# A change to a kernel

A Trainium2 kernel in raw Bass. Each change is traced through the code before it is run; then its result is given, and at the end why.

## The inputs

From the reference program:

~~~python
D_MODEL = 1024
BATCH = 1
SEQ = 128
DEPTH = 1
DEC_BATCH = 1
DEC_SEQ = 256
PAST_LEN = 128
GRID_W = 64
N_HEADS = 8
Q_LORA = 512
KV_LORA = 256
QK_NOPE = 64
QK_ROPE = 32
V_HEAD = 64
QK_HEAD = QK_NOPE + QK_ROPE
ATTN_SCALE = QK_HEAD ** -0.5
ROPE_BASE = 10000.0
Q_BLOCK = 128
FN_GROUPS = 4
FN_GROUP_W = 128
FN_WIDTH = FN_GROUPS * FN_GROUP_W
N_GROUPS = 4
EXPERTS_PER_GROUP = 4
N_EXPERTS = N_GROUPS * EXPERTS_PER_GROUP
TOP_K_EXPERTS = 2
D_EXPERT = 512
EPS = 1e-6
IN_WIDTH = Q_LORA + KV_LORA + QK_ROPE + FN_WIDTH + 2 * D_MODEL
IN_OFFSETS = (Q_LORA, Q_LORA + KV_LORA, Q_LORA + KV_LORA + QK_ROPE, Q_LORA + KV_LORA + QK_ROPE + FN_WIDTH, Q_LORA + KV_LORA + QK_ROPE + FN_WIDTH + D_MODEL)
kernel_name = "hybrid_mla_fnet_hmoe_diffusion_step"
~~~

The reference program's inputs, by name, type and shape:

~~~text
x_prompt: float32 [1, 128, 1024]
x_sample: float32 [1, 256, 1024]
cache_ckv: float32 [1, 1, 128, 256]
cache_kpe: float32 [1, 1, 128, 32]
c: float32 [1, 1024]
c_ctx: float32 [1024]
w_mod: float32 [1, 1024, 6144]
b_mod: float32 [1, 6144]
norm1_g: float32 [1, 1024]
w_in: float32 [1, 1024, 3360]
q_a_norm_g: float32 [1, 512]
w_q_b: float32 [1, 512, 768]
kv_a_norm_g: float32 [1, 256]
w_kv_b: float32 [1, 256, 1024]
q_norm_g: float32 [1, 96]
k_norm_g: float32 [1, 96]
w_attn_o: float32 [1, 512, 1024]
w_fnet: float32 [1, 512, 1024]
w_out: float32 [1, 1024, 1024]
norm2_g: float32 [1, 1024]
w_router_group: float32 [1, 1024, 4]
b_router_group: float32 [1, 4]
w_router_expert: float32 [1, 1024, 16]
b_router_expert: float32 [1, 16]
w_exp_gate: float32 [1, 16, 1024, 512]
w_exp_up: float32 [1, 16, 1024, 512]
w_exp_down: float32 [1, 16, 512, 1024]
~~~

## The kernel

This version passes the check below. Parts that the changes do not touch are left out, as marked.

~~~python
from contextlib import ExitStack
import numpy as np
import concourse.bass as bass
from concourse import mybir
F32 = mybir.dt.float32
I32 = mybir.dt.int32
ALU = mybir.AluOpType
ACT = mybir.ActivationFunctionType
AX = mybir.AxisListType
P = 128
D = 1024
KC = D // P
NT = 3
NTOK = NT * P
Q_LORA, KV_LORA, ROPE, NOPE, VH, H = 512, 256, 32, 64, 64, 8
QKH = NOPE + ROPE
FNW, FG = 512, 4
TOKW = Q_LORA + KV_LORA + ROPE + FNW
# ... lines 19 to 22 left out
DE = 512
EPS = 1e-6
SCALE = QKH ** -0.5
SLOTS = 64
MAX_TILES = NTOK // SLOTS
# ... lines 28 to 33 stand in the diff
C_SL, C_SC, C_RC, C_RS, C_DESC = 768, 1792, 2048, 2080, 2112
NCON = 2128
def constants():
    t = np.zeros((P, NCON), np.float64)
# ... lines 38 to 53 left out
    for tt in range(2):
# ... lines 55 to 61 left out
class Steps:
    def __init__(self, sem, names):
        self.sem, self.names, self.count = sem, names, 0
        self.value = {n: i + 1 for i, n in enumerate(names)}
        assert len(self.value) == len(names)
    def at(self, name):
        return self.sem, self.value[name]
    def mark(self, name):
# ... lines 70 to 98 stand in the diff
    s += [f"PV {len(UNITS) - 1}"]
    s += [f"AF {c}" for c in range(KC)] + [f"out {t}" for t in range(NT)]
    s += [f"h2T {t}" for t in range(NT)] + ["router", "rank"]
    return s
def dve_order():
    s = ["silu c", "vec out"] + [f"xn {t}" for t in range(NT)] + ["modrow 0", "mod cols"]
    s += [f"hT {t}" for t in range(NT)]
    for what, i in DVE_MIDDLE:
        s += [n % i for n in {"tok": ["nr %s", "ckv %s"], "T": ["Tev %s"], "kh": ["kh %s"], "kn": ["rk %s", "kn %s"],
                              "qn": ["rq %s", "qn %s"]}[what]]
    s += ["mx 0"]
    for u in range(len(UNITS)):
# ... lines 111 to 118 stand in the diff
    for t in range(NT):
        s += [f"x1 {t}", f"h2 {t}"]
    return s + ["gmax", "top2", "masks", "tab", "slots"]
def act_order():
    s = ["exp c", "rsx", *(f"hT {t}" for t in range(NT))]
# ... lines 124 to 136 stand in the diff
        if t:
            s.append(f"h2T {t - 1}")
    return s + ["h2T 2", "gexp", "dexp"]
def program(nc, a):
    ctx = ExitStack()
    with ctx:
        def sb(name, shape, dt=F32):
            return ctx.enter_context(nc.sbuf_tensor(name, shape, dt))
        def sem(name):
            return ctx.enter_context(nc.semaphore(name))
        con = sb("con", [P, NCON])
        x_sb = sb("x_sb", [P, NT, D])
        hT = sb("hT", [P, KC, NTOK])
        work = sb("work", [P, 5632])
        yTt = sb("yTt", [P, 1536])
        big = sb("big", [P, 9 * PIECE])
# ... lines 153 to 158 left out
        def piece(n):
            return big[:, n * PIECE:(n + 1) * PIECE]
        wqb = x_sb[:, :, :].rearrange("p a b -> p (a b)").rearrange("p (k n) -> p k n", k=4)
        vv = work[:, 0:2048].rearrange("p (s n) -> p s n", s=4)
        qaT = work[:, 2048:3584].rearrange("p (k n) -> p k n", k=4)
        ckvT = work[:, 3584:4608].rearrange("p (k r n) -> p k r n", k=2, r=4)
        ckv = work[:, 4608:5632].rearrange("p (r n) -> p r n", r=4)
        yT = yTt[:, :].rearrange("p (g n) -> p g n", g=4)
        misc = piece(4)
        wkvb = misc[:, 0:2048].rearrange("p (k n) -> p k n", k=2)
        bmod = misc[:, 2048:3584].rearrange("p (j n) -> p j n", j=3)
        modrow = misc[:, 3584:4096]
        A0 = 5 * PIECE
        gates = big[:, A0:A0 + 6144].rearrange("p (c n) -> p c n", c=16)
        qan = big[:, A0:A0 + 1024].rearrange("p (b n) -> p b n", b=2)
        fn = big[:, A0 + 1024:A0 + 2560].rearrange("p (t n) -> p t n", t=NT)
        qh = big[:, A0 + 2560:A0 + 3328].rearrange("p (h n) -> p h n", h=H)
# ... lines 176 to 181 left out
        fA = big[:, A0 + 13312:A0 + 16384].rearrange("p (g n) -> p g n", g=4)
        c32 = big[:, A0 + 13312:A0 + 13568].rearrange("p (k m) -> p k m", k=KC)
        c32_late = bmod[:, 0, 0:256].rearrange("p (k m) -> p k m", k=KC)
# ... lines 185 to 233 left out
        B = [ctx.enter_context(nc.psum_tensor(f"bank{i}", [P, 512], F32)) for i in range(8)]
        modd = nc.dram_tensor("mod_rows", (2, 4096), F32, kind="Internal").ap()
        slots = nc.dram_tensor("slots", (SLOT_ROWS, D), F32, kind="Internal").ap()
        pe_done, v_done, a_done = sem("pe_done"), sem("dve_done"), sem("act_done")
        PE = Steps(pe_done, pe_steps())
# ... lines 239 to 247 stand in the diff
        d_scat, d_xmore, d_ymore = map(sem, ("d_scatter", "d_xg_more", "d_y_more"))
        d_xg = [sem(f"d_xg{s}") for s in range(ESLOTS)]
        d_y0 = [sem(f"d_y_slot{s}") for s in range(ESLOTS)]
        d_gath = [sem(f"d_gather{t}") for t in range(NT)]
        all_stored = sem("all_stored")
# ... lines 253 to 265 stand in the diff
            s, k = ring[key]
            eng.wait_ge(d_ring[s], 16 * k)
        def rpiece(key, width):
# ... lines 269 to 278 stand in the diff
        block = ctx.enter_context(nc.Block())
        @block.sync
        def _(sp):
            sp.dma_start(vrow[0:8, :], a["c_ctx"].rearrange("(k n) -> k n", n=P)).then_inc(d_vec, 16)
# ... lines 283 to 289 stand in the diff
                    sp.dma_start(x_sb[:, 1 + q, :], a["x_sample"][0, q * P:(q + 1) * P, :]).then_inc(d_x[1 + q], 16)
                sp.dma_start(rpiece(("mod0", q), 2048), wmod[:, 2 * q:2 * q + 2, 0:2048]).then_inc(d_ring[q], 16)
            sp.wait_ge(zero_done, 2)
            for r in range(2):
                sp.dma_start(bmod[r:r + 97:32, :, :], a["b_mod"][0].rearrange("(j g n) -> g j n", j=3, g=4)).then_inc(d_bmod, 16)
            sp.dma_start(kvg, a["kv_a_norm_g"].to_broadcast([P, KV_LORA])).then_inc(d_small, 16)
            sp.dma_start(qng, a["q_norm_g"].to_broadcast([P, QKH])).then_inc(d_small, 16)
            sp.dma_start(kng, a["k_norm_g"].to_broadcast([P, QKH])).then_inc(d_small, 16)
            sp.dma_start(rb[:, 0:4], a["b_router_group"].to_broadcast([P, NG])).then_inc(d_small, 16)
            sp.dma_start(rb[:, 4:20], a["b_router_expert"].to_broadcast([P, NE])).then_inc(d_small, 16)
            sp.dma_start(ckv[:, 3, :], a["cache_ckv"][0, 0]).then_inc(d_cache, 16)
            sp.dma_start(kpe[:, 3, :], a["cache_kpe"][0, 0]).then_inc(d_cache, 16)
            sp.dma_start(wkvb, a["w_kv_b"][0].rearrange("(k p) n -> p k n", p=P)).then_inc(d_kvb, 16)
            def load(key):
                n = order.index(key)
                if n >= RING1:
                    sp.wait_ge(*PE.at(used[order[n - RING1]]))
                kind, q = key
                s = ring[key][0]
                if kind.startswith("mod"):
# ... lines 310 to 317 stand in the diff
                    src = win[:, :, c0:c0 + 512]
                elif kind == "out":
                    dst, src = rpiece(key, D), a["w_out"][0].rearrange("(k p) n -> p k n", p=P)[:, 4 * q:4 * q + 4, :]
                else:
# ... lines 322 to 342 stand in the diff
                sp.dma_start(modd[r, 2048:4096].rearrange("(g n) -> g n", g=4), modrow[r:r + 97:32, :]).then_inc(d_mod2, 16)
# ... lines 344 to 350 stand in the diff
            sp.wait_ge(d_mod2, 32)
            for v in range(3):
                for r in range(2):
                    sp.dma_start(bc[:, v, r, :], modd[r:r + 1, v * D:(v + 1) * D].to_broadcast([P, D])).then_inc(d_bc, 16)
            sp.dma_start(g2b, a["norm2_g"].to_broadcast([P, D])).then_inc(d_bc, 16)
            sp.dma_start(wr[:, :, 0:NG], a["w_router_group"][0].rearrange("(k p) n -> p k n", p=P)).then_inc(d_bc, 16)
            sp.dma_start(wr[:, :, NG:NG + NE], a["w_router_expert"][0].rearrange("(k p) n -> p k n", p=P)).then_inc(d_bc, 16)
            wg = a["w_exp_gate"][0].rearrange("e (k p) n -> p e k n", p=P)
            wu = a["w_exp_up"][0].rearrange("e (k p) n -> p e k n", p=P)
            wd = a["w_exp_down"][0].rearrange("e (k p) n -> p e k n", p=P)
            def load_gate(e, s):
                sp.dma_start(piece(3 * s).rearrange("p (k n) -> p k n", n=DE), wg[:, e]).then_inc(d_gu[s], 16)
            def load_up(e, s):
                sp.dma_start(piece(3 * s + 1).rearrange("p (k n) -> p k n", n=DE), wu[:, e]).then_inc(d_gu[s], 16)
            def load_down(e, s):
                sp.dma_start(piece(3 * s + 2).rearrange("p (k n) -> p k n", n=D), wd[:, e]).then_inc(d_dn[s], 16)
            sp.wait_ge(*PE.at("AF 7"))
            load_gate(0, 0)
            load_gate(1, 1)
            load_up(1, 1)
            sp.wait_ge(*PE.at("out 2"))
            load_up(0, 0)
            load_down(0, 0)
            sp.wait_ge(*V.at("h2 2"))
            load_down(1, 1)
            sp.wait_ge(*PE.at("router"))
            load_gate(2, 2)
            load_up(2, 2)
            load_down(2, 2)
# ... lines 380 to 396 left out
                def at(j):
                    t = nc.s_assert_within(sp.snap(first + j), 0, ALL_TILES - 1, skip_runtime_bounds_check_because=
                                           "16 experts' counts, 768 in all, are at most 28 tiles")
                    return sp.snap(t + 2), t
# ... lines 401 to 421 left out
            for r in range(2):
                sp.dma_start(g5[:, r, :], modd[r:r + 1, 3 * D:4 * D].to_broadcast([P, D])).then_inc(d_g5, 16)
            results(NE - 2, (NE - 2) % ESLOTS)
            results(NE - 1, (NE - 1) % ESLOTS)
            for t in range(NT):
                sp.wait_ge(fin, t + 1)
                dst = a["y_prompt"][0] if t == 0 else a["y_sample"][0, (t - 1) * P:t * P, :]
                sp.dma_start(dst, x_sb[:, t, :]).then_inc(d_out, 16)
# ... lines 430 to 432 left out
        def _(pool):
            nc.gpsimd.memset(c32, 0.0).then_inc(zero_done, 1)
            nc.gpsimd.memset(bmod, 0.0).then_inc(zero_done, 1)
            nc.gpsimd.memset(epsc, EPS).then_inc(zero_done, 1)
            nc.gpsimd.memset(yTt[:, 0:D], 0.0).then_inc(zero_done, 1)
# ... lines 438 to 451 left out
        def _(pe):
            mm, tr = nc.tensor.matmul, nc.tensor.transpose
            pe.wait_ge(d_con, 16)
            pe.wait_ge(d_vec, 64)
            tr(B[0][:, 0:28], vrow[0:28, :], ident[0:28, 0:28])
            pe.wait_ge(*V.at("silu c"))
            tr(B[0][:, 32:48], srow[0:16, :], ident[0:16, 0:16]).then_inc(*PE.mark("vecT"))
            for t in range(NT):
                pe.wait_ge(*V.at(f"xn {t}"))
# ... lines 461 to 474 stand in the diff
            pe.wait_ge(*V.at("modrow 0"))
            for i4 in range(4):
                i = tr(B[0][:, i4 * P:(i4 + 1) * P], modrow[:, i4 * P:(i4 + 1) * P], ident)
            i.then_inc(*PE.mark("modT"))
            def tok(t):
                b = 1 if t % 2 == 0 else 4
                if t == 2:
# ... lines 482 to 494 stand in the diff
                    i = mm(B[b + 2][:, :], lhs, w[:, 800:1312], start=(k == 0), stop=(k == KC - 1))
                i.then_inc(*PE.mark(f"tok {t}"))
            def lora_T(r):
                if r == "c":
                    pe.wait_ge(d_cache, 32)
                    pe.wait_ge(*V.at("mod cols"))
                else:
                    pe.wait_ge(*V.at(f"ckv {r}"))
                    pe.wait_ge(*A.at(f"qan {r}"))
                    pe.wait_ge(*V.at("Tev %s" % {0: "c", 1: 0, 2: 1}[r]))
                    if r == 0:
                        pe.wait_ge(*V.at("modrow 0"))
# ... lines 507 to 510 left out
                i.then_inc(*PE.mark(f"T {r}"))
            def kv_b(r):
                pe.wait_ge(*V.at(f"Tev {r}"))
                if r == "c":
                    pe.wait_ge(d_kvb, 16)
                    pe.wait_ge(*A.at("fn 2"))
                    pe.wait_ge(*A.at("qan 1"))
                else:
                    prev = {0: "c", 1: 0, 2: 1}[r]
                    pe.wait_ge(*V.at(f"kh {prev}"))
                    pe.wait_ge(*A.at(f"vv {prev}"))
# ... lines 522 to 525 left out
                i.then_inc(*PE.mark(f"KV {r}"))
            def q_b(t):
                pe.wait_ge(*V.at(f"Tev {t}"))
                if t == 0:
                    pe.wait_ge(d_qb, 16)
                    pe.wait_ge(*A.at("qan 2"))
                    pe.wait_ge(*V.at("ckv 2"))
                else:
                    pe.wait_ge(*A.at(f"qh {t - 1}"))
# ... lines 535 to 538 left out
                i.then_inc(*PE.mark(f"QB {t}"))
# ... lines 540 to 544 left out
            def xk(r):
                pe.wait_ge(*V.at(f"kn {r}"))
                pe.wait_ge(*A.at(last_x[-1] if last_x else "fA 1"))
                heads_T(kh, f"XK {r}")
                last_x.append(f"kT {r}")
            def xq(t):
                pe.wait_ge(*V.at(f"qn {t}"))
                pe.wait_ge(*A.at(last_x[-1]))
                heads_T(qh, f"XQ {t}")
                last_x.append(f"qT {t}")
# ... lines 555 to 562 stand in the diff
                    pe.wait_ge(*A.at(f"fA {g - 1}"))
                for s in range(2):
                    mm(bl[:, :], fn[:, 1 + s, g * P:(g + 1) * P], con[:, C_SL + s * 512:C_SL + (s + 1) * 512],
                       start=(s == 0), stop=(s == 1))
                mm(bx[:, 0:256], fn[:, 0, g * P:(g + 1) * P], con[:, C_SC:C_SC + 256], start=True,
                   stop=True).then_inc(*PE.mark(f"FA {g}"))
            def fourier_ch(part):
                if part == 0:
                    pe.wait_ge(*A.at("fA 3"))
                    for pair in range(2):
                        b = (B[7], B[0])[pair]
                        mm(b[:, :], dft_c, fA[:, 2 * pair:2 * pair + 2, 0:256], start=True, stop=False)
                        i = mm(b[:, :], dft_s, fA[:, 2 * pair:2 * pair + 2, 256:512], start=False, stop=True)
                else:
                    pe.wait_ge(*A.at("yT 0"))
# ... lines 578 to 586 stand in the diff
                    pe.wait_ge(*A.at(f"p {u - 2}"))
                else:
                    pe.wait_ge(*A.at("qT 2"))
# ... lines 590 to 613 stand in the diff
                if u >= 2:
                    pe.wait_ge(*A.at(f"pT {u - 2}"))
                for kt in range(1 if t == 0 else 3):
                    i = tr(B[3 + u % 2][:, kt * P:(kt + 1) * P], probs[:, u % 2, kt * P:(kt + 1) * P], ident)
                i.then_inc(*PE.mark(f"PT {u}"))
            def pv(u):
# ... lines 620 to 623 left out
                    pe.wait_ge(*V.at(f"oT {pair - 2}"))
                slots = [3] if t == 0 else [0, 1, 2]
                o = B[5 + pair % 2][VH * (h % 2):VH * (h % 2) + VH, t * P:(t + 1) * P]
# ... lines 627 to 638 stand in the diff
            pv(len(UNITS) - 1)
            pe.wait_ge(*V.at("oT 3"))
            arrived(pe, ("attn_o", 0))
            arrived(pe, ("fnet", 0))
            wa, wf = rpiece(("attn_o", 0), D), rpiece(("fnet", 0), D)
            for c in range(KC):
                if c >= 2:
                    pe.wait_ge(*V.at(f"u {c - 2}"))
                for k in range(4):
                    mm(B[1 + c % 2][:, 0:NTOK], wa[:, k, c * P:(c + 1) * P], oT[:, k, :], start=(k == 0), stop=(k == 3))
                for k in range(4):
                    i = mm(B[3 + c % 2][:, 0:NTOK], wf[:, k, c * P:(c + 1) * P], yT[:, k, :], start=(k == 0), stop=(k == 3))
                i.then_inc(*PE.mark(f"AF {c}"))
            OB = [(5, 6), (7, 0), (5, 6)]
            pe.wait_ge(*V.at("u 7"))
            arrived(pe, ("out", 0))
            arrived(pe, ("out", 1))
            for t in range(NT):
# ... lines 657 to 685 left out
            def tile(T1, s, j, rows_in, weights_in):
# ... lines 687 to 693 left out
                pe.wait_ge(d_gu[s], weights_in[0])
# ... lines 695 to 705 left out
                pe.wait_ge(d_dn[s], weights_in[1])
# ... lines 707 to 727 left out
        def _(v):
# ... lines 729 to 755 left out
            for t in range(NT):
                ts(x_sb[:, t, :], x_sb[:, t, :], rsx[:, t:t + 1], None, ALU.mult).then_inc(*V.mark(f"xn {t}"))
            v.wait_ge(*PE.at("mod0"))
            v.wait_ge(d_bmod, 32)
            tt(modrow, B[7][:, :], bmod[:, 0, :], ALU.add).then_inc(*V.mark("modrow 0"))
# ... lines 761 to 766 left out
            i.then_inc(*V.mark("mod cols"))
            order()
            cp(c32_late, c32)
            for t in range(NT):
# ... lines 771 to 774 left out
                i.then_inc(*V.mark(f"hT {t}"))
            def tok(t):
                b = 1 if t % 2 == 0 else 4
                v.wait_ge(*A.at(f"rs {t}"))
                if t == 0:
                    v.wait_ge(d_small, 80)
# ... lines 781 to 785 left out
                stt(out=ckv[:, t, :], in0=B[b + 1][:, 0:256], scalar=rs[:, 9:10], in1=kvg, op0=ALU.mult,
                    op1=ALU.mult).then_inc(*V.mark(f"ckv {t}"))
            def lora(r):
                v.wait_ge(*PE.at(f"T {r}"))
# ... lines 790 to 793 left out
            def k_in(r):
                v.wait_ge(*A.at(f"vv {r}"))
                if r != "c":
                    v.wait_ge(*PE.at("XK %s" % {0: "c", 1: 0, 2: 1}[r]))
                for half in range(2):
                    cp(kh[:, 4 * half:4 * half + 4, 0:NOPE], B[3 + half][:, :].rearrange("p (h n) -> p h n", h=4)[:, :, 0:NOPE])
                if r == "c":
                    v.wait_ge(d_cache, 32)
# ... lines 802 to 804 left out
            def head_norm(x, gain, t, rs_step, step):
# ... lines 806 to 811 left out
                ts(ms[:, 0:8], ss[:, 0:8], 1.0 / QKH, EPS, ALU.mult, ALU.add).then_inc(*V.mark(rs_step))
                v.wait_ge(*A.at(rs_step))
                rsqrt(rs[:, 0:8], ms[:, 0:8], nw[:, 0:8])
                order()
                tt(x, x, rs[:, 0:8].unsqueeze(2).to_broadcast([P, H, QKH]), ALU.mult)
# ... lines 817 to 822 stand in the diff
                    c0 = (t - 1) * 16
                    cos = con[:, C_RC + c0:C_RC + c0 + 16].rearrange("p (a f) -> p a f", a=2).unsqueeze(1).to_broadcast([P, H, 2, 8])
                    sin = con[:, C_RS + c0:C_RS + c0 + 16].rearrange("p (a f) -> p a f", a=2).unsqueeze(1).to_broadcast([P, H, 2, 8])
# ... lines 826 to 836 left out
            def qn(t):
                v.wait_ge(*A.at(f"qh {t}"))
                head_norm(qh, qng, t, f"rq {t}", f"qn {t}")
            does = {"tok": tok, "T": lora, "kh": k_in, "kn": kn, "qn": qn}
# ... lines 841 to 848 left out
            def normalise(u):
                h, t = UNITS[u]
                v.wait_ge(*A.at(f"p {u}"))
                nc.vector.reciprocal(ri[:, u % 2:u % 2 + 1], sm[:, u % 2:u % 2 + 1])
# ... lines 853 to 865 stand in the diff
                    order()
                    nc.vector.reciprocal(gates[:, c, :], gates[:, c, :])
            def pair_out(pair):
                v.wait_ge(*PE.at(f"PV {6 * pair + 5}"))
                cp(oT[:, pair, :], B[5 + pair % 2][:, 0:NTOK]).then_inc(*V.mark(f"oT {pair}"))
            row_max(0)
            for u in range(len(UNITS)):
# ... lines 873 to 880 stand in the diff
            for c in range(KC):
                v.wait_ge(*PE.at(f"AF {c}"))
                order()
                tt(uT[:, c, :], B[1 + c % 2][:, 0:NTOK], gates[:, c, :], ALU.mult)
                tt(otmp[:, 0:NTOK], B[3 + c % 2][:, 0:NTOK], gates[:, 8 + c, :], ALU.mult)
                order()
                tt(uT[:, c, :], uT[:, c, :], otmp[:, 0:NTOK], ALU.add).then_inc(*V.mark(f"u {c}"))
# ... lines 888 to 891 left out
            for t in range(NT):
# ... lines 893 to 899 left out
                tt(x_sb[:, t, :], x_sb[:, t, :], otmp[:, :], ALU.add).then_inc(*V.mark(f"x1 {t}"))
# ... lines 901 to 908 left out
                tt(h2[:, t, :], h2[:, t, :], bc[:, 1, r, :], ALU.add).then_inc(*V.mark(f"h2 {t}"))
# ... lines 910 to 945 left out
            tt(MM, M1, M2, ALU.add).then_inc(*V.mark("masks"))
# ... lines 947 to 968 left out
            src, dst = cA, cB
            for sh in (1, 2, 4, 8):
# ... lines 971 to 973 left out
                src, dst = dst, src
# ... lines 975 to 1030 left out
        def _(act):
            av = nc.scalar.activation
# ... lines 1033 to 1045 left out
            act.wait_ge(*V.at("mod cols"))
            for t in range(NT):
                act.wait_ge(*PE.at(f"xT{t}"))
                r = min(t, 1)
                for k in range(KC // 2, KC):
                    i = av(hT[:, k, t * P:(t + 1) * P], B[1 + 2 * t + k // 4][:, (k % 4) * P:(k % 4 + 1) * P], ACT.Identity,
                           scale=a1T[:, r, k:k + 1], bias=shT[:, r, k:k + 1])
                i.then_inc(*A.mark(f"hT {t}"))
# ... lines 1054 to 1056 left out
            for q, done in enumerate(d_y0 + [d_ymore]):
                act.dma_start(slots[cuts[q] * P:cuts[q + 1] * P, :].rearrange("(c p) n -> p c n", p=P),
                              yTt[:, 0:D].unsqueeze(1).to_broadcast([P, cuts[q + 1] - cuts[q], D])).then_inc(done, 16)
            def tok(t):
                b = 1 if t % 2 == 0 else 4
                act.wait_ge(*PE.at(f"tok {t}"))
                if t:
                    act.wait_ge(*V.at(f"ckv {t - 1}"))
# ... lines 1065 to 1068 left out
                av(kpe[:, t, :], B[b + 1][:, 256:288], ACT.Copy).then_inc(*A.mark(f"kpe {t}"))
                av(fn[:, t, :], B[b + 2][:, :], ACT.Copy).then_inc(*A.mark(f"fn {t}"))
                act.wait_ge(*V.at(f"nr {t}"))
                if t == 2:
                    act.wait_ge(*PE.at("T 0"))
                av(qan[:, t % 2, :], B[b][:, :], ACT.Copy, scale=rs[:, 8:9]).then_inc(*A.mark(f"qan {t}"))
            def values(r):
                act.wait_ge(*PE.at(f"KV {r}"))
# ... lines 1077 to 1079 left out
                i.then_inc(*A.mark(f"vv {r}"))
            def rstart(name):
                act.wait_ge(*V.at(name))
                rsqrt0(rs[:, 0:8], ms[:, 0:8]).then_inc(*A.mark(name))
            def q_in(t):
                act.wait_ge(*PE.at(f"QB {t}"))
                if t:
                    act.wait_ge(*PE.at(f"XQ {t - 1}"))
                for half in range(2):
                    i = av(qh[:, 4 * half:4 * half + 4, :], B[1 + half][:, 0:384].rearrange("p (h n) -> p h n", h=4), ACT.Copy)
                i.then_inc(*A.mark(f"qh {t}"))
# ... lines 1091 to 1095 left out
            def fourier_seq(g):
                bl, bx = (B[5], B[6]) if g < 2 else (B[7], B[0])
                act.wait_ge(*PE.at(f"FA {g}"))
                av(fA[:, g, 0:512], bl[:, :], ACT.Copy)
                av(fA[:, g, 512:768], bx[:, 0:256], ACT.Copy).then_inc(*A.mark(f"fA {g}"))
            def fourier_ch(part):
                act.wait_ge(*PE.at(f"FB {part}"))
                if part == 0:
                    for done in d_y0 + [d_ymore]:
                        act.wait_ge(done, 16)
                    for pair in range(2):
                        i = av(yT[:, 2 * pair:2 * pair + 2, P:NTOK], (B[7], B[0])[pair][:, :].rearrange("p (g n) -> p g n", g=2), ACT.Copy)
# ... lines 1108 to 1114 stand in the diff
                does[what](i)
            def exps(u):
                h, t = UNITS[u]
                act.wait_ge(*V.at(f"mx {u}"))
# ... lines 1119 to 1121 left out
                av(probs[:, u % 2, 0:n], B[1 + u % 2][:, 0:n], ACT.Exp, scale=SCALE, bias=mx[:, 2 + u % 2:3 + u % 2],
                   accum_out=sm[:, u % 2:u % 2 + 1])
                act.drain().then_inc(*A.mark(f"p {u}"))
            exps(0)
# ... lines 1126 to 1135 stand in the diff
                n = P if UNITS[u][1] == 0 else 384
                av(pT[:, u % 2, 0:n], B[3 + u % 2][:, 0:n], ACT.Copy).then_inc(*A.mark(f"pT {u}"))
            def h2T_out(t):
# ... lines 1139 to 1152 left out
            av(e2, e2, ACT.Exp).then_inc(*A.mark("gexp"))
            act.wait_ge(*V.at("top2"))
            av(rd, rd, ACT.Exp).then_inc(*A.mark("dexp"))
            act.wait_ge(*V.at("tab"))
            def tile(T1):
                act.wait_ge(t_xeTp, T1)
                av(xeT, B[2][:, :].rearrange("p (i g s) -> p i g s", i=4, g=2), ACT.Copy).then_inc(t_xeTs, 1)
                act.wait_ge(t_g, T1)
                av(eg, B[0][:, 0:256], ACT.Exp, scale=-1.0).then_inc(t_exp, 1)
                act.wait_ge(t_aTp, T1)
                av(actT, B[3][:, 0:256].rearrange("p (j g s) -> p j g s", j=2, g=2), ACT.Copy).then_inc(t_aTs, 1)
# ... lines 1164 to 1177 left out
def kernel(**inputs):
# ... lines 1179 to 1182 left out
    for name in INS:
        x = np.ascontiguousarray(inputs[name])
        arrays[f"in_{name}"] = x
        aps[name] = nc.dram_tensor(f"in_{name}", x.shape, mybir.dt.from_np(x.dtype), kind="ExternalInput").ap()
    arrays["in_const_table"] = constants()
    aps["const_table"] = nc.dram_tensor("in_const_table", (P, NCON), F32, kind="ExternalInput").ap()
    for name, shape in OUTS:
        aps[name] = nc.dram_tensor(f"out_{name}", shape, F32, kind="ExternalOutput").ap()
# ... lines 1191 to 1193 left out
~~~

## The check

Each version is built for the chip and then run in the instruction-level simulator with its race detector on. The run must end, and the outputs must be finite and agree with the reference within bounds. A version can fail by a data race, a semaphore race, a deadlock, NaN or inf, wrong values, a read of memory that it has not written, or a refusal by the build. The simulator fills memory that was never written with NaN and refuses most reads of bytes that still belong to an earlier tile.

## Change 1, to the kernel above

~~~diff
--- before.py
+++ after.py
@@ -28,6 +28,7 @@
 ALL_TILES = NE + 2 * NTOK // SLOTS
 SLOT_ROWS = -(-(ALL_TILES + 1) * SLOTS // P) * P
 PIECE = 4096
+TOKK = 5
 RING1 = 4
 ESLOTS = 3
 C_ID, C_ONE, C_TRI, C_IOTA, C_FC, C_FS = 0, 128, 256, 384, 512, 640
@@ -70,29 +71,36 @@
         assert self.names[self.count] == name, (name, self.names[self.count])
         self.count += 1
         return self.sem, 1
-FILLERS = [("g", 0), ("g", 1), ("g", 2), ("g", 3), ("mod", 1), ("g", 8), ("g", 9), ("g", 10), ("g", 11), ("mod", 2),
-           ("g", 4), ("g", 5), ("g", 6), ("g", 7), ("g", 12), ("g", 13), ("g", 14), ("g", 15)]
+PARTS = {"g": 2, "mod": 4}
+FILL = [("g", 13), ("g", 14), ("mod", 1, 0), ("g", 15), ("mod", 1, 1), ("g", 12), ("g", 8), ("mod", 1, 2), ("g", 9), ("mod", 1, 3),
+        ("g", 10), ("g", 11), ("g", 4), ("mod", 2, 0), ("g", 5), ("mod", 2, 1), ("g", 6), ("g", 7),
+        ("g", 0), ("mod", 2, 2), ("g", 1), ("mod", 2, 3), ("g", 2), ("g", 3)]
+FILL = [x for f in FILL for x in ([(f[0], f[1], 0), (f[0], f[1], 1)] if len(f) == 2 else [f])]
+EARLY_BANK = {13: 5, 14: 6}
+EARLY = 4
 UNITS = [(h, t) for h in range(H) for t in range(NT)]
-MIDDLE = [("tok", 0), ("T", "c"), ("tok", 1), ("T", 0), ("tok", 2), ("KV", "c"), ("T", 1), ("FA", 0), ("FA", 1),
+AT = [[FILL[n] for n in range(EARLY, len(FILL)) if (n - EARLY) * len(UNITS) // (len(FILL) - EARLY) == u] for u in range(len(UNITS))]
+def ends(u):
+    return [(k, c) for k, c, part in AT[u] if part == PARTS[k] - 1]
+MIDDLE = [("tok", 0), ("T", "c"), ("tok", 1), ("T", 0), ("tok", 2), ("G", 13), ("KV", "c"), ("T", 1), ("G", 14), ("FA", 0), ("FA", 1),
           ("KV", 0), ("XK", "c"), ("QB", 0), ("T", 2), ("FA", 2), ("XK", 0), ("KV", 1), ("FA", 3), ("XQ", 0),
           ("QB", 1), ("XK", 1), ("KV", 2), ("FB", 0), ("XQ", 1), ("QB", 2), ("XK", 2), ("FB", 1), ("XQ", 2)]
 ROW = {"c": 3, 0: 0, 1: 1, 2: 2}
 KSLOT = {"c": 0, 1: 1, 2: 2, 0: 3}
 DVE_MIDDLE = [("tok", 0), ("T", "c"), ("tok", 1), ("T", 0), ("tok", 2), ("kh", "c"), ("T", 1), ("kn", "c"),
               ("kh", 0), ("kn", 0), ("T", 2), ("qn", 0), ("kh", 1), ("kn", 1), ("qn", 1), ("kh", 2), ("kn", 2), ("qn", 2)]
-ACT_MIDDLE = [("tok", 0), ("tok", 1), ("tok", 2), ("vv", "c"), ("rk", "c"), ("fA", 0), ("fA", 1), ("vv", 0), ("rk", 0),
+ACT_MIDDLE = [("tok", 0), ("tok", 1), ("tok", 2), ("vv", "c"), ("rk", "c"), ("ge", 13), ("ge", 14), ("fA", 0), ("fA", 1), ("vv", 0), ("rk", 0),
               ("kT", "c"), ("qh", 0), ("rq", 0), ("fA", 2), ("kT", 0), ("vv", 1), ("rk", 1), ("fA", 3), ("qT", 0),
               ("qh", 1), ("rq", 1), ("kT", 1), ("vv", 2), ("rk", 2), ("yT", 0), ("qT", 1), ("qh", 2), ("rq", 2),
               ("kT", 2), ("yT", 1), ("qT", 2)]
 def pe_steps():
     s = ["vecT"] + [f"xT{t}" for t in range(NT)] + ["mod0", "modT"]
-    s += [f"{k} {i}" for k, i in MIDDLE]
+    s += [f"fill g {i}" if k == "G" else f"{k} {i}" for k, i in MIDDLE]
     s += ["S 0"]
     for u in range(len(UNITS)):
         if u + 1 < len(UNITS):
             s.append(f"S {u + 1}")
-        if u < len(FILLERS):
-            s.append("fill %s %d" % FILLERS[u])
+        s += ["fill %s %d" % f for f in ends(u)]
         s.append(f"PT {u}")
         if u:
             s.append(f"PV {u - 1}")
@@ -111,8 +119,7 @@
         s.append(f"pn {u}")
         if u + 1 < len(UNITS):
             s.append(f"mx {u + 1}")
-        if 1 <= u <= len(FILLERS) and FILLERS[u - 1][0] == "mod":
-            s.append("modrow %d" % FILLERS[u - 1][1])
+        s += ["modrow %d" % c for k, c in (ends(u - 1) if u else []) if k == "mod"]
         if u and u % 6 == 0:
             s.append(f"oT {u // 6 - 1}")
     s += ["oT 3"] + [f"u {c}" for c in range(KC)]
@@ -124,13 +131,12 @@
     for what, i in ACT_MIDDLE:
         s += [n % i for n in {"tok": ["rs %s", "kpe %s", "fn %s", "qan %s"], "vv": ["vv %s"], "rk": ["rk %s"],
                               "qh": ["qh %s"], "rq": ["rq %s"], "kT": ["kT %s"], "qT": ["qT %s"], "fA": ["fA %s"],
-                              "yT": ["yT %s"]}[what]]
+                              "yT": ["yT %s"], "ge": ["ge %s"]}[what]]
     s += ["p 0"]
     for u in range(len(UNITS)):
         if u + 1 < len(UNITS):
             s.append(f"p {u + 1}")
-        if u < len(FILLERS) and FILLERS[u][0] == "g":
-            s.append("ge %d" % FILLERS[u][1])
+        s += ["ge %d" % c for k, c in ends(u) if k == "g"]
         s.append(f"pT {u}")
     for t in range(NT):
         s += [f"rs2 {t}"]
@@ -239,9 +245,10 @@
         V = Steps(v_done, dve_order())
         A = Steps(a_done, act_order())
         zero_done = sem("zero_done")
-        d_vec, d_con, d_small, d_cache, d_kvb, d_qb, d_bmod = map(sem, ("d_vec", "d_con", "d_small", "d_cache", "d_kvb", "d_qb", "d_bmod"))
+        d_vec, d_con, d_con2, d_small, d_cache, d_kvb, d_qb, d_bmod = map(sem, ("d_vec", "d_con", "d_con2", "d_small", "d_cache", "d_kvb", "d_qb", "d_bmod"))
         d_x = [sem(f"d_x{t}") for t in range(NT)]
         d_xre, d_mod1, d_mod2, d_bc, d_g5, d_out, d_outc = map(sem, ("d_xre", "d_mod1", "d_mod2", "d_bc", "d_g5", "d_out", "d_outc"))
+        d_tokw = [sem(f"d_tokw{q}") for q in range(2)]
         d_ring = [sem(f"d_ring{i}") for i in range(RING1)]
         d_gu = [sem(f"d_gu{s}") for s in range(ESLOTS)]
         d_dn = [sem(f"d_dn{s}") for s in range(ESLOTS)]
@@ -253,13 +260,13 @@
         t_g, t_u, t_xeTp, t_xeTs = map(sem, ("t_gate", "t_up", "t_xeT_psum", "t_xeT_sbuf"))
         t_exp, t_act, t_aTp, t_aTs, t_y, t_ye = map(sem, ("t_exp", "t_act", "t_actT_psum", "t_actT_sbuf", "t_down", "t_y_sbuf"))
         fin = sem("y_ready")
+        tokw0 = big[:, A0 + 6144:A0 + 6144 + TOKK * TOKW].rearrange("p (k n) -> p k n", k=TOKK)
         win = a["w_in"][0].rearrange("(k p) n -> p k n", p=P)
         wmod = a["w_mod"][0].rearrange("(k p) n -> p k n", p=P)
-        TOKK = [(0, 3), (3, 6), (6, 8)]
         ring, n = {}, 0
-        order = [("mod0", q) for q in range(4)] + [("tokw", q) for q in range(3)] + [("gate", 0)]
-        order += [("mod1", q) for q in range(4)] + [("gate", 1)] + [("mod2", q) for q in range(4)]
-        order += [("gate", 2), ("gate", 3), ("attn_o", 0), ("fnet", 0), ("out", 0), ("out", 1)]
+        order = [("mod0", q) for q in range(4)] + [("tokw", 1), ("gate", 0), ("mod1", 0), ("mod1", 1), ("gate", 1), ("mod1", 2),
+                                                   ("mod1", 3), ("gate", 2), ("mod2", 0), ("mod2", 1), ("gate", 3), ("mod2", 2),
+                                                   ("mod2", 3), ("attn_o", 0), ("fnet", 0), ("out", 0), ("out", 1)]
         for n, key in enumerate(order):
             ring[key] = (n % RING1, n // RING1 + 1)
         def arrived(eng, key):
@@ -269,10 +276,15 @@
             s = ring[key][0]
             return big[:, s * PIECE:s * PIECE + (PIECE // width) * width].rearrange("p (k n) -> p k n", n=width)
         used = {("mod0", q): "mod0" for q in range(4)}
-        used |= {("tokw", q): "tok 2" for q in range(3)}
-        used |= {("mod1", q): "fill mod 1" for q in range(4)} | {("mod2", q): "fill mod 2" for q in range(4)}
-        GCH = {0: [0, 1, 2, 3], 1: [8, 9, 10, 11], 2: [4, 5, 6, 7], 3: [12, 13, 14, 15]}
-        used |= {("gate", q): "fill g %d" % GCH[q][-1] for q in range(4)}
+        used[("tokw", 1)] = "tok 2"
+        GCH = {0: [12, 13, 14, 15], 1: [8, 9, 10, 11], 2: [4, 5, 6, 7], 3: [0, 1, 2, 3]}
+        used |= {("gate", q): "fill g %d" % [f[1] for f in FILL if f[0] == "g" and f[1] in GCH[q]][-1] for q in range(4)}
+        fills_done, last = {}, None
+        for k, c, part in reversed(FILL[EARLY:]):
+            if part == PARTS[k] - 1:
+                last = "fill %s %d" % (k, c)
+            if k == "mod":
+                used[(f"mod{c}", part)] = last
         def routed(eng, e):
             return (eng.value_load(tab[0:1, bass.ds(16 + e, 1)], min_val=0, max_val=ALL_TILES),
                     eng.value_load(tab[0:1, bass.ds(e, 1)], min_val=1, max_val=MAX_TILES))
@@ -283,7 +295,7 @@
             sp.dma_start(vrow[8:16, :], a["c"].rearrange("b (k n) -> (b k) n", n=P)).then_inc(d_vec, 16)
             sp.dma_start(vrow[16:24, :], a["norm1_g"].rearrange("b (k n) -> (b k) n", n=P)).then_inc(d_vec, 16)
             sp.dma_start(vrow[24:28, :], a["q_a_norm_g"].rearrange("b (k n) -> (b k) n", n=P)).then_inc(d_vec, 16)
-            sp.dma_start(con[:, :], a["const_table"]).then_inc(d_con, 16)
+            sp.dma_start(con[:, 0:128], a["const_table"][:, 0:128]).then_inc(d_con, 16)
             sp.dma_start(x_sb[:, 0, :], a["x_prompt"][0]).then_inc(d_x[0], 16)
             for q in range(4):
                 if q < 2:
@@ -310,8 +322,7 @@
                     j = int(kind[3])
                     dst, src = rpiece(key, 2048), wmod[:, 2 * q:2 * q + 2, 2048 * j:2048 * j + 2048]
                 elif kind == "tokw":
-                    k0, k1 = TOKK[q]
-                    dst, src = rpiece(key, TOKW)[:, 0:k1 - k0, :], win[:, k0:k1, 0:TOKW]
+                    dst, src = rpiece(key, TOKW)[:, 0:KC - TOKK, :], win[:, TOKK:KC, 0:TOKW]
                 elif kind == "gate":
                     dst = rpiece(key, 512)
                     c0 = GATE0 + GCH[q][0] * P
@@ -322,21 +333,23 @@
                     w = a["w_attn_o"] if kind == "attn_o" else a["w_fnet"]
                     dst, src = rpiece(key, D), w[0].rearrange("(k p) n -> p k n", p=P)
                 sp.dma_start(dst, src).then_inc(d_ring[s], 16)
-            for q in range(3):
-                load(("tokw", q))
+            for q, (k0, k1) in enumerate(((0, 2), (2, TOKK))):
+                sp.dma_start(tokw0[:, k0:k1, :], win[:, k0:k1, 0:TOKW]).then_inc(d_tokw[q], 16)
+            load(("tokw", 1))
             load(("gate", 0))
+            sp.dma_start(con[:, 128:NCON], a["const_table"][:, 128:NCON]).then_inc(d_con2, 16)
             sp.wait_ge(*PE.at("xT2"))
             sp.dma_start(wqb, a["w_q_b"][0].rearrange("(k p) n -> p k n", p=P)).then_inc(d_qb, 16)
             sp.wait_ge(*V.at("ckv 0"))
             sp.wait_ge(*A.at("kpe 0"))
             sp.dma_start(a["new_ckv"][0, 0], ckv[:, 0, :]).then_inc(d_outc, 16)
             sp.dma_start(a["new_kpe"][0, 0], kpe[:, 0, :]).then_inc(d_outc, 16)
-            for key in order[8:17]:
+            for key in order[6:14]:
                 load(key)
             sp.wait_ge(*V.at("modrow 1"))
             for r in range(2):
                 sp.dma_start(modd[r, 0:2048].rearrange("(g n) -> g n", g=4), modrow[r:r + 97:32, :]).then_inc(d_mod1, 16)
-            for key in order[17:19]:
+            for key in order[14:17]:
                 load(key)
             sp.wait_ge(*V.at("modrow 2"))
             for r in range(2):
@@ -344,7 +357,7 @@
             sp.wait_ge(*PE.at("QB 2"))
             sp.dma_start(x_sb[:, 0, :], a["x_prompt"][0]).then_inc(d_xre, 16)
             sp.dma_start(x_sb[:, 1:3, :], a["x_sample"][0].rearrange("(t p) n -> p t n", p=P)).then_inc(d_xre, 16)
-            for key in order[19:23]:
+            for key in order[17:21]:
                 load(key)
             sp.wait_ge(*V.at("u 7"))
             sp.wait_ge(d_mod1, 32)
@@ -461,14 +474,13 @@
                 for k in range(KC):
                     i = tr(B[1 + 2 * t + k // 4][:, (k % 4) * P:(k % 4 + 1) * P], x_sb[:, t, k * P:(k + 1) * P], ident)
                 i.then_inc(*PE.mark(f"xT{t}"))
-            def modulation(j, bank):
-                for k in range(KC):
-                    key = (f"mod{j}", k // 2)
-                    if k % 2 == 0:
-                        arrived(pe, key)
-                    for g in range(4):
-                        i = mm(bank[32 * g:32 * g + 32, :], (c32_late if j else c32)[:, k, :], rpiece(key, 2048)[:, k % 2, 512 * g:512 * g + 512],
-                               start=(k == 0), stop=(k == KC - 1))
+            def modulation(j, bank, quarters=range(4)):
+                for q in quarters:
+                    arrived(pe, (f"mod{j}", q))
+                    for k in (2 * q, 2 * q + 1):
+                        for g in range(4):
+                            i = mm(bank[32 * g:32 * g + 32, :], (c32_late if j else c32)[:, k, :],
+                                   rpiece((f"mod{j}", q), 2048)[:, k % 2, 512 * g:512 * g + 512], start=(k == 0), stop=(k == KC - 1))
                 return i
             pe.wait_ge(*V.at("vec out"))
             modulation(0, B[7]).then_inc(*PE.mark("mod0"))
@@ -482,13 +494,16 @@
                     pe.wait_ge(*A.at("qan 0"))
                     pe.wait_ge(*V.at("ckv 0"))
                 else:
-                    for x in range(NT):
+                    for x in range(min(t + 2, NT)):
                         pe.wait_ge(*V.at(f"hT {x}"))
                         pe.wait_ge(*A.at(f"hT {x}"))
                 for k in range(KC):
-                    key = ("tokw", [0, 0, 0, 1, 1, 1, 2, 2][k])
-                    arrived(pe, key)
-                    w = rpiece(key, TOKW)[:, k - TOKK[key[1]][0], :]
+                    if k < TOKK:
+                        pe.wait_ge(d_tokw[0 if k < 2 else 1], 16)
+                        w = tokw0[:, k, :]
+                    else:
+                        arrived(pe, ("tokw", 1))
+                        w = rpiece(("tokw", 1), TOKW)[:, k - TOKK, :]
                     lhs = hT[:, k, t * P:(t + 1) * P]
                     mm(B[b][:, :], lhs, w[:, 0:512], start=(k == 0), stop=(k == KC - 1))
                     mm(B[b + 1][:, 0:288], lhs, w[:, 512:800], start=(k == 0), stop=(k == KC - 1))
@@ -555,8 +570,9 @@
             def fourier_seq(g):
                 bl, bx = (B[5], B[6]) if g < 2 else (B[7], B[0])
                 if g == 0:
+                    pe.wait_ge(d_con2, 16)
                     pe.wait_ge(*A.at("fn 2"))
-                    pe.wait_ge(*A.at("qan 1"))
+                    pe.wait_ge(*A.at("ge 14"))
                 elif g == 2:
                     pe.wait_ge(*V.at("Tev 2"))
                 else:
@@ -578,9 +594,6 @@
                     mm(B[7][:, :], dft_c, fA[:, :, 512:640], start=True, stop=False)
                     i = mm(B[7][:, :], dft_s, fA[:, :, 640:768], start=False, stop=True)
                 i.then_inc(*PE.mark(f"FB {part}"))
-            does = {"tok": tok, "T": lora_T, "KV": kv_b, "QB": q_b, "XK": xk, "XQ": xq, "FA": fourier_seq, "FB": fourier_ch}
-            for what, i in MIDDLE:
-                does[what](i)
             def scores(u):
                 h, t = UNITS[u]
                 if u >= 2:
@@ -590,24 +603,31 @@
                 k0, kn = (384, P) if t == 0 else (0, 384)
                 mm(B[1 + u % 2][:, 0:kn], qT[0:QKH, h, t * P:(t + 1) * P], kT[0:QKH, h, k0:k0 + kn], start=True,
                    stop=True).then_inc(*PE.mark(f"S {u}"))
-            def fill(n):
-                kind, c = FILLERS[n]
-                bank = B[7] if n % 2 == 0 else B[0]
-                if n >= 2:
-                    pk, pc = FILLERS[n - 2]
-                    pe.wait_ge(*(A.at(f"ge {pc}") if pk == "g" else V.at(f"modrow {pc}")))
+            def fill(kind, c, part):
+                if kind == "mod":
+                    if part == 0:
+                        pe.wait_ge(*(A.at("yT 1") if c == 1 else V.at("modrow 1")))
+                    i = modulation(c, B[7], [part])
                 else:
-                    pe.wait_ge(*A.at("yT 1"))
-                if kind == "mod":
-                    modulation(c, bank).then_inc(*PE.mark(f"fill mod {c}"))
-                    return
-                q = [q for q in GCH if c in GCH[q]][0]
-                arrived(pe, ("gate", q))
-                w = rpiece(("gate", q), 512)
-                c0 = (c - GCH[q][0]) * P
-                for k in range(KC):
-                    i = mm(bank[:, 0:NTOK], w[:, k, c0:c0 + P], hT[:, k, :], start=(k == 0), stop=(k == KC - 1))
-                i.then_inc(*PE.mark(f"fill g {c}"))
+                    early = c in EARLY_BANK
+                    bank = B[EARLY_BANK[c]] if early else B[0]
+                    if part == 0:
+                        if early:
+                            for prior in ("fn 1", "qan 1"):
+                                pe.wait_ge(*A.at(prior))
+                            pe.wait_ge(*V.at("ckv 1"))
+                        else:
+                            prev = [x[1] for x in FILL if x[0] == "g"][::2]
+                            pe.wait_ge(*A.at("ge %d" % prev[prev.index(c) - 1]))
+                            pe.wait_ge(*A.at("yT 0"))
+                    q = [q for q in GCH if c in GCH[q]][0]
+                    arrived(pe, ("gate", q))
+                    w = rpiece(("gate", q), 512)
+                    c0 = (c - GCH[q][0]) * P
+                    for k in range(4 * part, 4 * part + 4):
+                        i = mm(bank[:, 0:NTOK], w[:, k, c0:c0 + P], hT[:, k, :], start=(k == 0), stop=(k == KC - 1))
+                if part == PARTS[kind] - 1:
+                    i.then_inc(*PE.mark(f"fill {kind} {c}"))
             def probs_T(u):
                 h, t = UNITS[u]
                 pe.wait_ge(*V.at(f"pn {u}"))
@@ -627,12 +647,19 @@
                 for n, s in enumerate(slots):
                     i = mm(o, vv[:, s, h * VH:(h + 1) * VH], pT[:, u % 2, n * P:(n + 1) * P], start=(n == 0), stop=(n == len(slots) - 1))
                 i.then_inc(*PE.mark(f"PV {u}"))
+            def early_gate(c):
+                for part in range(2):
+                    fill("g", c, part)
+            does = {"tok": tok, "T": lora_T, "KV": kv_b, "QB": q_b, "XK": xk, "XQ": xq, "FA": fourier_seq, "FB": fourier_ch,
+                    "G": early_gate}
+            for what, i in MIDDLE:
+                does[what](i)
             scores(0)
             for u in range(len(UNITS)):
                 if u + 1 < len(UNITS):
                     scores(u + 1)
-                if u < len(FILLERS):
-                    fill(u)
+                for f in AT[u]:
+                    fill(*f)
                 probs_T(u)
                 if u:
                     pv(u - 1)
@@ -817,6 +844,7 @@
                 order()
                 i = tt(x, x, gain.unsqueeze(1).to_broadcast([P, H, QKH]), ALU.mult)
                 if t in (1, 2):
+                    v.wait_ge(d_con2, 16)
                     order()
                     pe4 = x[:, :, NOPE:QKH].rearrange("p h (a b f) -> p h a b f", a=2, b=2)
                     x1, x2 = pe4[:, :, :, 0, :], pe4[:, :, :, 1, :]
@@ -853,13 +881,12 @@
                 order()
                 pr = probs[:, u % 2, 0:P if t == 0 else 384]
                 ts(pr, pr, ri[:, u % 2:u % 2 + 1], None, ALU.mult).then_inc(*V.mark(f"pn {u}"))
-            def filled(n):
-                kind, c = FILLERS[n]
+            def filled(kind, c):
                 if kind == "mod":
                     v.wait_ge(*PE.at(f"fill mod {c}"))
                     if c == 2:
                         v.wait_ge(d_mod1, 32)
-                    tt(modrow, B[7 if n % 2 == 0 else 0][:, :], bmod[:, c, :], ALU.add).then_inc(*V.mark(f"modrow {c}"))
+                    tt(modrow, B[7][:, :], bmod[:, c, :], ALU.add).then_inc(*V.mark(f"modrow {c}"))
                 else:
                     v.wait_ge(*A.at(f"ge {c}"))
                     ts(gates[:, c, :], gates[:, c, :], 1.0, None, ALU.add)
@@ -873,8 +900,8 @@
                 normalise(u)
                 if u + 1 < len(UNITS):
                     row_max(u + 1)
-                if 1 <= u <= len(FILLERS):
-                    filled(u - 1)
+                for f in ends(u - 1) if u else [("g", c) for c in EARLY_BANK]:
+                    filled(*f)
                 if u and u % 6 == 0:
                     pair_out(u // 6 - 1)
             pair_out(3)
@@ -1108,7 +1135,11 @@
                 else:
                     i = av(yT[:, :, 0:P], B[7][:, :].rearrange("p (g n) -> p g n", g=4), ACT.Copy)
                 i.then_inc(*A.mark(f"yT {part}"))
-            does = {"tok": tok, "vv": values, "rk": lambda r: rstart(f"rk {r}"), "rq": lambda t: rstart(f"rq {t}"), "qh": q_in,
+            def gate_exp(c):
+                act.wait_ge(*PE.at(f"fill g {c}"))
+                av(gates[:, c, :], B[EARLY_BANK.get(c, 0)][:, 0:NTOK], ACT.Exp,
+                   scale=-1.0).then_inc(*A.mark(f"ge {c}"))
+            does = {"ge": gate_exp, "tok": tok, "vv": values, "rk": lambda r: rstart(f"rk {r}"), "rq": lambda t: rstart(f"rq {t}"), "qh": q_in,
                     "kT": lambda r: heads_out(kT, KSLOT[r] * P, f"XK {r}", f"kT {r}"),
                     "qT": lambda t: heads_out(qT, t * P, f"XQ {t}", f"qT {t}"), "fA": fourier_seq, "yT": fourier_ch}
             for what, i in ACT_MIDDLE:
@@ -1126,10 +1157,9 @@
             for u in range(len(UNITS)):
                 if u + 1 < len(UNITS):
                     exps(u + 1)
-                if u < len(FILLERS) and FILLERS[u][0] == "g":
-                    c = FILLERS[u][1]
-                    act.wait_ge(*PE.at(f"fill g {c}"))
-                    av(gates[:, c, :], B[7 if u % 2 == 0 else 0][:, 0:NTOK], ACT.Exp, scale=-1.0).then_inc(*A.mark(f"ge {c}"))
+                for k, c in ends(u):
+                    if k == "g":
+                        gate_exp(c)
                 act.wait_ge(*PE.at(f"PT {u}"))
                 if u >= 2:
                     act.wait_ge(*PE.at(f"PV {u - 2}"))
~~~

### Trace

1. The diff, in order.
- `TOKK = 5` is added. `FILLERS` becomes `FILL`, in parts placed per unit by `AT` and `ends`. `MIDDLE` and `ACT_MIDDLE` gain early gates 13 and 14, on banks 5 and 6.
- The PE, DVE and ACT step lists follow `ends`.
- New semaphores are `d_con2` and `d_tokw[0..1]`. `tokw0` is a view in `big`. `order`, `used` and `GCH` are rewritten.
- The `con` load is split into columns 0:128 and 128:NCON. The token weights load as two direct DMAs plus one ring piece. The slices of `order` become 6:14, 14:17 and 17:21.
- `modulation` takes quarters. `tok` waits on fewer `hT` steps and reads `tokw0`. `fourier_seq(0)` waits for `d_con2` and `ge 14`.
- `fill` works by part, modulations in B[7] and gates in B[0] or an early bank. `head_norm` waits for `d_con2`. `filled`, `gate_exp` and their calls change.

2. `tokw0` space. TOKW = 512+256+32+512 = 1312, times 5 = 6560. The view spans A0+6144 to A0+12704, above `gates` (ends A0+6144) and below `c32` (A0+13312). The ring piece needs 3*1312 = 3936 of 4096. Who else uses the middle of this region early stands in left-out lines 176-181, so nothing is concluded about it. Chunks 0-1 come under `d_tokw[0]`, 2-4 under `d_tokw[1]`, one DMA per semaphore, each awaited at 16.

3. `tok` waits. `tok 0` waits for `hT` 0 and 1, which frees banks 1-4; it writes B[1], B[2], B[3] and reads columns 0:128 of hT. `tok 1` waits for all three (`min(3, 3)`), then writes B[4], B[5], B[6], the home of xT2 (banks 5 and 6). The early gates need all of hT and come later on the PE. This holds.

4. Early gates. Gate 13 writes B[5] and gate 14 B[6]; tok 1 last used both, and `fn 1`, `qan 1`, `ckv 1` are awaited. FA 0 writes B[5] and B[6] after `ge 14`, and ACT marks `ge 13` before `ge 14`. Closed by `pe.wait_ge(*A.at("ge 14"))`.

5. Split constants. The PE uses `ident` under `d_con`; FA 0 waits `d_con2` before reading C_SL, and the later `dft_c` uses follow it on the PE. DVE waits `d_con2` before C_RC in `head_norm`, where later table reads on DVE come after.

6. FILL expanded has 16*2+8 = 40 entries. Indices 0-3 are gates 13 and 14; index 4 is mod 1 part 0; 5-6 gate 15; 7 mod 1 part 1; 8-9 gate 12; 12 and 15 mod 1 parts 2 and 3; 22, 25, 32, 35 mod 2; 36-37 gate 2; 38-39 gate 3.
Bank use: mod 1 part 0 awaits `yT 1` before B[7]; gate 15 awaits `ge 14` and `yT 0` before B[0]; later gates await the previous `ge`. Mod 2 part 0 awaits `modrow 1`. The modulation group stays open in B[7] while gates use B[0], another bank, and the Trainium skill (PSUM page) says a `first_mm` clears only its own bank and quadrants. Sound.

7. Do the ring loads deadlock? Indices: mod0 0-3, tokw 4, gate0 5, mod1.0 6, mod1.1 7, gate1 8, mod1.2 9, mod1.3 10, gate2 11, mod2.0 12, mod2.1 13, gate3 14, mod2.2 15, mod2.3 16, attn_o 17, fnet 18, out0 19, out1 20.
- Load 8 waits `tok 2`; load 9 waits gate0's last use, `fill g 12` (FILL 9), and is needed at FILL 12.
- Load 12 waits `fill g 11` (FILL 19), needed at 22.
- Load 14 waits `fill mod 1`, needed at 30. Load 15 waits `fill g 7` (29), needed at 32.
- Load 18 waits `fill g 3`, needed at AF 0.
Every wait is on an earlier PE step than the need. No cycle.

8. Is every gate finished by DVE? `AT` puts n at unit (n-4)*24//36. For n = 4 this gives 0; n = 22 gives 12; n = 38 gives 816//36 = 22; n = 39 gives 840//36 = 23. So `ends(23)` is `[("g", 3)]`. DVE runs `for f in ends(u - 1) if u else [("g", c) for c in EARLY_BANK]` for u = 0..23: unit 0 takes 13 and 14, unit 1 takes ends(0), unit 23 takes ends(22). Then `pair_out(3)` follows, and the AF loop. `filled("g", 3)` is never called. `gates[:, 3, :]` keeps exp(-x) with neither +1 nor reciprocal, and `tt(uT[:, c, :], ..., gates[:, c, :], ALU.mult)` uses it at c = 3. Finite but wrong values follow.

9. Ring slots against the fixed expert pieces. Which pieces hold the late weights? `ring[key] = (n % RING1, ...)`. In the old order, of 23 keys, attn_o was 19 (slot 3), fnet 20 (slot 0), out0 21 (slot 1), out1 22 (slot 2). The new order has 21 keys: attn_o slot 1, fnet slot 2, out0 19 % 4 = 3, out1 20 % 4 = 0.

10. The SP code after these loads is unchanged: `sp.wait_ge(*PE.at("AF 7"))`, `load_gate(0, 0)`, `load_gate(1, 1)`, `load_up(1, 1)`, and only then `sp.wait_ge(*PE.at("out 2"))`. `load_gate(e, s)` writes `piece(3 * s)`: piece 0 for s = 0 and piece 3 for s = 1. Those were fnet and attn_o, finished at AF 7. Now they are out1 and out0, whose use by PE ends only at `out 2`.

11. Does anything else order them? PE awaits `("out", 0)` and `("out", 1)` after `u 7`, then runs the output projection; its matmuls are in left-out lines, but their weights are these ring pieces. SP's earlier waits (`V.at("u 7")`, `d_mod1`, `d_mod2`, `AF 7`) cover no `out` step. Even the loads themselves are unordered: SP never waits `d_ring[0]` or `d_ring[3]` before issuing a second DMA into the same bytes. The Trainium skill (DMA page) states that two DMAs through one engine or queue are not ordered, and only the completion semaphore orders them. So out1's load and `load_gate(0, 0)` write piece 0 unordered, as do out0's load and `load_gate(1, 1)` in piece 3.

12. Ranking. The overlap in pieces 0 and 3 exists on every schedule and is met during the output projection. The unfinished gate 3 is also certain, but shows only in the compared outputs at the end. The race detector should stop on the expert gate load first.

Verdict before the run: it fails with a data race (chance of passing: 2 in 100).

### Result

The version failed with a data race.

~~~text
RaceCondition: Single-core race (core 0)
WRITE(big) without proper synchronization with prior op READ(big) which is PE instruction #665, but this WRITE is only synchronized with PE instructions through #660. The current op is SDMA packets on HWDGE queue of SP (qSPDynamicHW) engines 0,1,2,3,4,5,6,7,8,9,10,11,12,13,14,15 (#60 on engine 0).
Prior Instruction I-1991 :  PE Matmult out=[dt.float32@bank5_set:[[512, 128], [1, 512]]] in=[dt.float32@big_set:[[36864, 128], [1, 512]], dt.float32@big_set+28160:[[36864, 128], [1, 128]]] start_tensor_calc=False stop_tensor_calc=False tile_size=(128, 128) tile_position=(0, 0) 
Current Instruction I-140 :  SP DMACopy wait:S[pe_done]>=131 out=[dt.float32@big_set:[[36864, 128], [512, 8], [1, 512]]] in=[dt.float32@in_w_exp_gate_set:[[512, 128], [65536, 8], [1, 512]]] queue=qSPDynamicHW mode=Copy oob_is_err=True cce_op=AluOpType.bypass single_packet=False ant_dge_precooked=True  update:S[d_gu0]+=16
~~~

## Trying a fix

Steps 9 and 10 found it: `pe_done>=131` is `AF 7`, covering PE #660, while #665 reads ("out", 1) in piece 0 as `load_gate(0, 0)` writes. The output weights need slots 1 and 2 again. Step 8's unfinished gate 3 also needs `ends(23)` on DVE.

~~~diff
--- before.py
+++ after.py
@@ -267,5 +267,5 @@
         order = [("mod0", q) for q in range(4)] + [("tokw", 1), ("gate", 0), ("mod1", 0), ("mod1", 1), ("gate", 1), ("mod1", 2),
                                                    ("mod1", 3), ("gate", 2), ("mod2", 0), ("mod2", 1), ("gate", 3), ("mod2", 2),
-                                                   ("mod2", 3), ("attn_o", 0), ("fnet", 0), ("out", 0), ("out", 1)]
+                                                   ("mod2", 3), ("out", 0), ("out", 1), ("attn_o", 0), ("fnet", 0)]
         for n, key in enumerate(order):
             ring[key] = (n % RING1, n // RING1 + 1)
@@ -905,4 +905,6 @@
                 if u and u % 6 == 0:
                     pair_out(u // 6 - 1)
+            for f in ends(len(UNITS) - 1):
+                filled(*f)
             pair_out(3)
             for c in range(KC):
~~~

Indices 17 to 20 now give `out` slots 1 and 2, `attn_o` slot 3 and `fnet` slot 0, so pieces 0 and 3 are free at `AF 7`. Load 18 waits for `fill g 3`, ahead of every consumer, so no cycle arises. DVE finishes gate 3 before `u 3`, and `u 7` then covers ACT's read of B[0], since DVE waited for `ge 3`. `ends(23)` marks no DVE step, so the counts stand. What remains is lifetimes in left-out lines. Chance of passing: 87 in 100.

The patched version passed the check.

The run confirms that the reordered keys and the added `ends(len(UNITS) - 1)` loop pass together; neither was tested alone, and the patched version was not run on a chip. This cures the fault. It gives up issuing `attn_o` ahead of load 18's wait for `fill g 3`. "The output weights need slots 1 and 2" is too strong: by the printed waits, moving both expert gate loads behind `out 2` would end the race too, though that was not run. The projection's matmuls are left out; that #665 reads `("out", 1)` follows from its operand at the start of `big`, which is piece 0, and from the printed slots.

## Why change 1 failed

The rule comes from the code and the message: a DMA may overwrite bytes that another engine's instructions read only after a wait that covers their last reader. Before the change `fnet` (n = 20) sat in slot 0 and `attn_o` (n = 19) in slot 3, both finished at `AF 7`. A chip has no such wait either, so weights could be overwritten before use.

The trace in hindsight. Steps 9 to 11 decided it. The message settles the overlap in piece 0 with a PE read. It does not show the overlap in piece 3 or the unordered pairs of loads in step 11; both follow from the printed waits, but the run reported neither. Step 8's second fault follows from the printed lines, though the race ended the run before it could show: `ends(23)` is `[("g", 3)]`, and DVE stopped at `ends(22)`. The patched version adds the missing loop. Step 4 rests partly on left-out lines, the banks of `lora_T`. Step 5 rests on left-out readers of `con`. Step 2 leaves its left-out views open.

To carry over. When keys are added to or dropped from a load order whose slot is n % RING1, recompute the slot of every later key and compare it with each fixed-address load that follows, checking that its wait covers the last reader of the new occupant. When work is spread over loop units and consumed one unit late, check that the last unit's items are consumed after the loop.
